# A change to a kernel

A Trainium2 kernel in raw Bass. Each change is traced through the code before it is run; then its result is given, and at the end why.

## The inputs

From the reference program:

~~~python
D_MODEL = 1024
BATCH = 1
SEQ = 256
DEPTH = 2
HEAD_DIM = 64
N_HEADS_A = 4
N_HEADS_B = 6
N_HEADS_C = 6
WIDTH_A = N_HEADS_A * HEAD_DIM
WIDTH_B = N_HEADS_B * HEAD_DIM
WIDTH_C = N_HEADS_C * HEAD_DIM
MIX_WIDTH = WIDTH_A + WIDTH_B + WIDTH_C
DIFF_DIM = HEAD_DIM // 2
ROPE_THETA = 500000.0
ROPE_FRACTION = 4
Q_BLOCK = 128
DILATED_CONFIGS = ((128, 1), (512, 4), (2048, 16))
SW_BLOCK = 64
GRID_W = 64
NA_ROWS_MAX = 8
NA_COLS = 16
D_FF_DENSE = 2816
N_EXPERTS = 8
TOP_K = 2
D_FF_EXPERT = 3584
N_DENSE = (DEPTH + 1) // 2
N_MOE = DEPTH // 2
DEEPNORM_ALPHA = (2 * DEPTH) ** 0.25
DEEPNORM_BETA = (8 * DEPTH) ** -0.25
LN_EPS = 1e-5
NEG = -1e30
kernel_name = 'hybrid_diff_dilated_natten_moe_encoder'
_drawn_inputs = setup_inputs
def setup_inputs(seed: int = 0) -> dict:
    key = jax.random.key(seed)
    ks = jax.random.split(key, 18)
    D = D_MODEL
    f32 = jnp.float32
    def nrm(k, shape, scale):
        return jax.random.normal(k, shape, f32) * scale
    col_scale = np.ones(3 * MIX_WIDTH, np.float32)
    off = 0
    for w in (WIDTH_A, WIDTH_B, WIDTH_C):
        col_scale[off + 2 * w: off + 3 * w] = DEEPNORM_BETA
        off += 3 * w
    return {
        'x': nrm(ks[0], (BATCH, SEQ, D), 1.0),
        'w_in': nrm(ks[1], (DEPTH, D, 3 * MIX_WIDTH), D ** -0.5) * jnp.asarray(col_scale),
        'w_out': nrm(ks[2], (DEPTH, MIX_WIDTH, D), MIX_WIDTH ** -0.5 * DEEPNORM_BETA),
        'beta_mix': 1.0 + nrm(ks[3], (DEPTH, MIX_WIDTH), 0.02),
        'diff_lambda': nrm(ks[4], (DEPTH, 4, DIFF_DIM), 0.1),
        'diff_norm_g': 1.0 + nrm(ks[5], (DEPTH, HEAD_DIM), 0.02),
        'na_rpb': nrm(ks[6], (DEPTH, N_HEADS_C, 2 * NA_ROWS_MAX - 1, 2 * NA_COLS - 1), 0.02),
        'ln1_g': 1.0 + nrm(ks[7], (DEPTH, D), 0.02),
        'ln1_b': nrm(ks[8], (DEPTH, D), 0.02),
        'ln2_g': 1.0 + nrm(ks[9], (DEPTH, D), 0.02),
        'ln2_b': nrm(ks[10], (DEPTH, D), 0.02),
        'ffn_w_gate': nrm(ks[11], (N_DENSE, D, D_FF_DENSE), D ** -0.5),
        'ffn_w_up': nrm(ks[12], (N_DENSE, D, D_FF_DENSE), D ** -0.5),
        'ffn_w_down': nrm(ks[13], (N_DENSE, D_FF_DENSE, D), D_FF_DENSE ** -0.5 * DEEPNORM_BETA),
        'moe_w_router': nrm(ks[14], (N_MOE, D, N_EXPERTS), D ** -0.5),
        'moe_w_gate': nrm(ks[15], (N_MOE, N_EXPERTS, D, D_FF_EXPERT), D ** -0.5),
        'moe_w_up': nrm(ks[16], (N_MOE, N_EXPERTS, D, D_FF_EXPERT), D ** -0.5),
        'moe_w_down': nrm(ks[17], (N_MOE, N_EXPERTS, D_FF_EXPERT, D), D_FF_EXPERT ** -0.5 * DEEPNORM_BETA),
    }
def setup_inputs(seed=0):
    import zlib
    import numpy as np
    out = dict(_drawn_inputs(seed))
    spreads = {}
    factors = {'beta_mix': 7.239, 'diff_lambda': 3.895, 'diff_norm_g': 8.0, 'na_rpb': 64.0}
    for name, (base, spread) in spreads.items():
        noise = np.random.default_rng([zlib.crc32(name.encode()), seed]).standard_normal(out[name].shape)
        drawn = base * np.exp(spread * noise) if base else spread * noise
        out[name] = __import__('jax').numpy.asarray(drawn.astype(out[name].dtype))
    for name, factor in factors.items():
        out[name] = (out[name] * factor).astype(out[name].dtype)
    return out
~~~

## The kernel

This version passes the check below. Parts that the changes do not touch are left out, as marked.

~~~python
from contextlib import ExitStack
import math
import numpy as np
import concourse.bass as bass
from concourse import mybir
P = 128
D = 1024
SEQ = 256
NT = SEQ // P
KT = D // P
DEPTH = 2
HD = 64
HA, HB, HC = 4, 6, 6
WA, WB, WC = HA * HD, HB * HD, HC * HD
# ... lines 15 to 18 left out
F_DENSE, F_EXP, NE = 2816, 3584, 8
# ... lines 20 to 23 left out
SMALL = P // 4
MAX_LARGE = min(NE, TOP * SEQ // (SMALL + 1))
CW = 512
# ... lines 27 to 31 left out
AX = mybir.AxisListType
QA, KA, VA = 0, WA, 2 * WA
QB, KB, VB = 3 * WA, 3 * WA + WB, 3 * WA + 2 * WB
QC, KC, VC = 3 * (WA + WB), 3 * (WA + WB) + WC, 3 * (WA + WB) + 2 * WC
# ... lines 36 to 41 left out
NH = 3
# ... lines 43 to 46 left out
U_OUT = D // 256
FFN_W = [CW] * (F_DENSE // CW) + [F_DENSE % CW]
U_FFN_COL = [2] * (F_DENSE // CW) + [1]
U_FFN = 2 * sum(U_FFN_COL) + F_DENSE // 256
BASE_IN = [0, U_IN + U_OUT + U_FFN]
BASE_OUT = [b + U_IN for b in BASE_IN]
BASE_FFN = BASE_OUT[0] + U_OUT
BASE_MOE = BASE_OUT[1] + U_OUT
WIDE = 2 * CW
NCH = 1 + (F_EXP - CW) // WIDE
PARTS = [2] + [4] * (NCH - 1)
HALVES_OF = [1] + [2] * (NCH - 1)
# ... lines 59 to 63 left out
GATHER_AT = 4
# ... lines 65 to 89 left out
TRIO, PAIR, REST = interleaved(2, 3), interleaved(1, 1), interleaved(0, 1)
U_TRIO, U_PAIR, U_REST = len(TRIO), len(PAIR), len(REST)
DUMMY = NE
AT_KEY, AT_LARGE, AT_TRIO, AT_PAIR, AT_REST = 24, 48, 49, 50, 51
# ... lines 94 to 158 left out
def encoder(nc, x, w_in, w_out, beta_mix, diff_lambda, diff_norm_g, na_rpb, ln1_g, ln1_b, ln2_g, ln2_b,
            ffn_w_gate, ffn_w_up, ffn_w_down, moe_w_router, moe_w_gate, moe_w_up, moe_w_down, table, out):
    ctx = ExitStack()
    with ctx:
        def sb(name, shape, dt=F32, scope=None):
            return (scope or ctx).enter_context(nc.sbuf_tensor(name, shape, dt))
        def sem(name):
            return ctx.enter_context(nc.semaphore(name))
        raw = sb("raw", [P, NR, UNIT])
# ... lines 168 to 175 stand in the diff
        tab = sb("tab", [P, TABLE_W])
        gain_a = sb("gain_a", [P, DEPTH, HD])
        router_parts = sb("router_parts", [P, KT, 2 * NE], F32R)
# ... lines 179 to 187 left out
        with ExitStack() as s:
            proj = sb("proj", [P, NT, QKV], scope=s)
            qk_hi = sb("qk_hi", [P, 2 * KT, SEQ], F32R, scope=s)
# ... lines 191 to 212 left out
        with ExitStack() as s:
            raw_last = sb("raw_last", [P, UNIT], scope=s)
            hT_hi = sb("hT_hi", [P, F_EXP // P, SEQ], F32R, scope=s)
            hT_lo = sb("hT_lo", [P, F_EXP // P, SEQ], F32R, scope=s)
            hid_last = sb("hid_last", [P, WIDE], scope=s)
# ... lines 218 to 232 left out
            first = sb("first", [P, NT, NE], scope=s)
# ... lines 234 to 236 left out
            gate = sb("gate", [P, 3, NT], scope=s)
# ... lines 238 to 243 left out
            order = sb("order", [P, NE], scope=s)
            place = sb("place", [P, NE], scope=s)
            counts = sb("counts", [P, 2], scope=s)
# ... lines 247 to 252 stand in the diff
            o, w = TABLE[name]
            v = tab[:, o:o + w]
            if len(shape) == 2:
                v = v.rearrange("p (a b) -> p a b", b=shape[1])
            return v
        ident = const("ident")
# ... lines 259 to 264 left out
        hi_done = sem("hi_done")
        lo_done = sem("lo_done")
        unit_used = sem("unit_used")
# ... lines 268 to 303 left out
        rstd_ready = sem("rstd_ready")
        ln_done = sem("ln_done")
        ln_half = sem("ln_half")
# ... lines 307 to 312 stand in the diff
        e_silu = sem("e_silu")
        e_hid = sem("e_hid")
        e_psum = sem("e_psum")
# ... lines 316 to 349 left out
        added = sem("added")
# ... lines 351 to 366 left out
        def gathers_behind(units):
            first = {-1 if units is REST else 0: 0}
# ... lines 369 to 383 left out
        def hidden_part(c, tt, h):
            at = TILE_AT[c] + 4 * h
            return (slice(None), slice(at, at + 4), slice(tt * P, (tt + 1) * P))
        def additions(units):
            adds = []
            for u, (who, i, kind, c, part) in enumerate(units):
# ... lines 390 to 392 left out
                    adds += [(spot + 1, 0, "S", i, q) for spot, quarters in scatter_units(units, i) for q in quarters]
            return [(u, who, i, q) for u, _, who, i, q in sorted(adds, key=lambda a: a[0:2])]
        def added_at(units, who, i, q):
# ... lines 396 to 401 stand in the diff
            pairs = [(h, h) for h in range(HA)] if kind == "a" else [(h, h + 1) for h in range(0, HB, 2)]
            GROUPS += [(seg, kind, qt, pair) for pair in pairs]
        NG = len(GROUPS)
        SEG_END = [max(i for i, g in enumerate(GROUPS) if g[0] == seg) + 1 for seg in range(len(SEGMENTS))]
# ... lines 406 to 420 left out
        QK_BANK = [2, 3, 0, 1, 2, 6, 7, 6]
        TOKEN_BANKS = (4, 5, 0, 1)
        MERGED_IN = {(10, 1): 0, (11, 1): 1}
# ... lines 424 to 429 stand in the diff
                return [(j, k) for j in range(4)]
            base, r = (4, k - 2) if k < 5 else (10, k - 5)
            if r < 2:
# ... lines 433 to 461 left out
        def _(sp):
            def load_tokens(tt):
                sp.dma_start(xtok[:, tt, :], x[0, tt * P:(tt + 1) * P, :]).then_inc(x_in[tt], 16)
            def load(n, src):
                if n >= NR:
                    sp.wait_ge(lo_done, n - NR + 1)
                fill(raw[:, n % NR, :], src, raw_in[n % NR], n == BASE_IN[0])
            def fill(to, src, landed, first):
                k = src.shape[1]
                to = to.rearrange("p (k n) -> p k n", k=k)
                if first:
                    sp.dma_start(to[:, 0:k // 2, :], src[:, 0:k // 2, :]).then_inc(first_in, 16)
                    sp.dma_start(to[:, k // 2:, :], src[:, k // 2:, :]).then_inc(landed, 16)
                else:
                    sp.dma_start(to, src).then_inc(landed, 16)
# ... lines 477 to 482 left out
            for l in range(DEPTH):
# ... lines 484 to 491 left out
                if l == 0:
                    cols = ffn_units(U_FFN_COL)
# ... lines 494 to 645 left out
        def _(act):
            act.dma_start(tab[:, 0:P], table[:, 0:P]).then_inc(ident_in, 16)
            def split_hi(n):
                act.wait_ge(raw_in[n % NR], 16 * (n // NR + 1))
                if n >= NH:
                    act.wait_ge(unit_used, n - NH + 1)
                nc.scalar.activation(w_hi[:, n % NH, :], raw[:, n % NR, :], ACT.Copy).then_inc(hi_done, 1)
            HALVES = (slice(0, UNIT // 2), slice(UNIT // 2, UNIT))
            def first_split_hi(n):
                act.wait_ge(first_in, 16)
                nc.scalar.activation(w_hi[:, n % NH, HALVES[0]], raw[:, n % NR, HALVES[0]], ACT.Copy).then_inc(first_hi, 1)
                act.wait_ge(raw_in[0], 16)
                nc.scalar.activation(w_hi[:, n % NH, HALVES[1]], raw[:, n % NR, HALVES[1]], ACT.Copy).then_inc(hi_done, 1)
            def static_split(n):
                if n < BASE_MOE:
                    split_hi(n)
            def transposed(rnd, tt):
                for half in range(2):
                    g = 2 * tt + half
                    act.wait_ge(t_psum, 4 * rnd + g + 1)
                    nc.scalar.activation(xT_hi[:, 4 * half:4 * half + 4, tt * P:(tt + 1) * P],
                                         bank[:, TOKEN_BANKS[g], :].rearrange("p (k t) -> p k t", t=P), ACT.Copy).then_inc(t_hi, 1)
            def qk_group(l, k):
                act.wait_ge(qk_psum, 8 * l + k + 1)
                nc.scalar.activation(qk_part(qk_hi, k), qk_psum_part(k), ACT.Copy).then_inc(qk_hi_in, 1)
            def merged_group(l, m):
                act.wait_ge(m_psum, N_MERGED * l + m + 1)
                nc.scalar.activation(merged_part(qk_hi, m), merged_psum_part(m), ACT.Copy).then_inc(m_hi, 1)
            def proj_copy(l, u, tt):
# ... lines 675 to 677 left out
                else:
                    act.wait_ge(unit_used, BASE_IN[l] + u + 1)
                nc.scalar.activation(proj[:, tt, j * CW:(j + 1) * CW], bank[:, 6 + tt, :],
                                     ACT.Copy).then_inc(proj_in, 1)
            def exps(l, a):
# ... lines 683 to 687 left out
                for i in range(2):
                    at = sum_column(kind, heads, i)
                    src = bank[:, 2 * (ga % 2) + i, 0:SEQ] if kind == "a" else score[:, ga % 2, i, :]
# ... lines 691 to 695 left out
            def prob_copy(l, a):
# ... lines 697 to 701 left out
                nc.scalar.activation(probT[:, ga % 2, 0:n, :], bank[:, 4, 0:n * P].rearrange("p (n q) -> p n q", q=P),
                                     ACT.Copy).then_inc(p_in, 1)
            def next_operand(rnd, n):
# ... lines 705 to 735 stand in the diff
                    transposed(0, 0)
                    act.dma_start(tab[:, P:], table[:, P:]).then_inc(consts_in, 16)
                    first_split_hi(0)
# ... lines 739 to 764 left out
                static_split(BASE_OUT[l] + 2)
# ... lines 766 to 774 left out
                static_split(BASE_OUT[l] + NH)
                merged_group(l, 3)
                prob_copy(l, 19)
                static_split(BASE_OUT[l] + 1 + NH)
                merged_group(l, 4)
# ... lines 780 to 786 stand in the diff
            act.wait_ge(led, 1)
            leader = act.value_load(lead[0:1, 0:1], min_val=0, max_val=NE - 1)
            act.wait_ge(pieces_in, 16 * NE)
            act.wait_ge(unit_used, BASE_MOE - NH + 1)
            nc.scalar.activation(w_hi[:, BASE_MOE % NH, HALVES[0]], first_piece(act.snap(leader * PIECE)), ACT.Copy).then_inc(first_hi, 1)
            act.wait_ge(diff_ready, 1)
            nc.scalar.activation(e_diff[:], top[:, 1, :], ACT.Exp).then_inc(diff_exped, 1)
            nc.scalar.activation(lam_exp[:], lam_exp[:], ACT.Silu)
# ... lines 795 to 798 left out
            def large_split(at, load, o, off, use):
                j, m = load[at[o]], BASE_MOE + o
                if o == 0 and at is LARGE_AT["trio"]:
                    act.wait_ge(block_in[0], 16)
                    nc.scalar.activation(w_hi[:, m % NH, HALVES[1]], block_buffer(0)[:, HALVES[1]], ACT.Copy).then_inc(hi_done, 1)
                    return
                act.wait_ge(block_in[j % NRE], 16 * (j // NRE + 1) + use)
                if o >= NH:
                    act.wait_ge(unit_used, BASE_MOE + at[o - NH] + 1 + off)
                elif at is LARGE_AT["trio"]:
                    act.wait_ge(unit_used, m - NH + 1)
                else:
                    act.wait_ge(unit_used, BASE_MOE + off)
                nc.scalar.activation(w_hi[:, m % NH, :], block_buffer(j), ACT.Copy).then_inc(hi_done, 1)
            def gathered_rows(item):
                act.wait_ge(rows_psum, item + 1)
                nc.scalar.activation(xg[:], bank[:, 5, 0:D // 4], ACT.Copy).then_inc(rows_in, 1)
            def gathered(item):
                act.wait_ge(gather_psum, item + 1)
                nc.scalar.activation(xs[:].rearrange("p (g a) j -> p a g j", a=2),
                                     bank[:, 5, D // 4:D // 2].rearrange("p (a g j) -> p a g j", a=2, j=SMALL),
                                     ACT.Copy).then_inc(g_in, 1)
            def small_half(c, kind, cs, used):
                act.wait_ge(unit_used, used)
# ... lines 823 to 826 left out
                nc.scalar.activation(hid_s[P // 2:P, c % 2, :], bank[P // 2:P, 6 if kind == "gate" else 7, :],
                                     ACT.Copy).then_inc(s_half, 1)
            def small_gate(c, cs):
                act.wait_ge(s_gate, cs + (c + 1))
                h = hid_s[0:SMALL * HALVES_OF[c], c % 2, :]
                nc.scalar.activation(h, h, ACT.Silu).then_inc(s_silu, 1)
            def small_hidden(c, cs):
                act.wait_ge(s_psum, cs + (c + 1))
                n = HALVES_OF[c]
                nc.scalar.activation(hs[:, TILE_AT[c]:TILE_AT[c] + 4 * n, :].rearrange("p (h k) j -> p k h j", h=n),
                                     bank[:, 5, 0:4 * n * SMALL].rearrange("p (k h j) -> p k h j", h=n, j=SMALL),
                                     ACT.Copy).then_inc(s_in, 1)
            def large_gate(c, tt, gb, eb, used):
                if tt == 0:
                    act.wait_ge(half_done, gb + (2 * c + 1))
                else:
                    act.wait_ge(unit_used, used)
# ... lines 844 to 846 left out
                nc.scalar.activation(hid_of[tt][:, 0:n * CW].rearrange("p (h n) -> p h n", h=n),
                                     bank[:, 2 * tt:2 * tt + n, :], ACT.Silu).then_inc(e_silu, 1)
            def large_hidden_hi(c, tt, h, eb):
                act.wait_ge(e_psum, eb + (group_number(c, tt, h) + 1))
                nc.scalar.activation(hT_hi[hidden_part(c, tt, h)],
                                     bank[:, 4, :].rearrange("p (k t) -> p k t", t=P), ACT.Copy).then_inc(e_hi, 1)
# ... lines 853 to 855 left out
            def run_units(units, at, load, off, use, large, small):
# ... lines 857 to 863 left out
                for u, (who, i, kind, c, part) in enumerate(units):
                    n = BASE_MOE + u
                    before = units[u - 1] if u else None
                    group = hidden_group(kind, c, part) if who == "L" else None
# ... lines 868 to 911 left out
        def _(dve):
# ... lines 913 to 929 left out
            def static_split(n):
                if n < BASE_MOE:
                    split_lo(n)
# ... lines 933 to 1009 left out
            def heads_out(l, seg):
                kind, qt = SEGMENTS[seg]
                c0, w, b0 = {"a": (QA, WA, 0), "b": (QB, WB, WA), "c": (QC, WC, WA + WB)}[kind]
                at = qt * WA if kind == "a" else 0
                return qt, c0, w, b0, bank[:, 5, at:at + w].rearrange("p (h d) -> p h d", d=HD)
            def squares(l, seg):
                qt, c0, w, b0, o = heads_out(l, seg)
# ... lines 1017 to 1022 left out
            def merge_a(l, seg):
                qt, c0, w, b0, o = heads_out(l, seg)
# ... lines 1025 to 1031 left out
                nc.vector.tensor_tensor(m, oa[:], rms_a[:].unsqueeze(2).broadcast_to([P, HA, HD]),
                                        ALU.mult).then_inc(merged, 1)
            def merge(l, seg):
                qt, c0, w, b0, o = heads_out(l, seg)
# ... lines 1036 to 1040 left out
                nc.vector.tensor_tensor(m, o, r.unsqueeze(2).broadcast_to([P, n, HD]), ALU.mult).then_inc(o_read, 1)
                dve.wait_ge(o_read, l * NSEG + seg + 1)
                mf = proj[:, qt, c0:c0 + w]
                nc.vector.tensor_tensor(mf, mf, row[:, b0:b0 + w], ALU.mult).then_inc(merged, 1)
            def norm_sums(ln, tt, v, banks=None, unit=0, between=None):
                for h in range(2):
                    vh = v[:, h * CW:(h + 1) * CW]
                    if banks:
# ... lines 1049 to 1051 left out
                        else:
                            dve.wait_ge(unit_used, unit + 1)
# ... lines 1054 to 1060 left out
                nc.vector.tensor_scalar(var_eps[:, tt:tt + 1], mean_var[:, tt, 1:2], EPS, None,
                                        ALU.add).then_inc(var_ready, 1)
            def normalise(ln, tt, v, gains):
# ... lines 1064 to 1068 left out
                nc.vector.scalar_tensor_tensor(v, v, rstd[:, tt:tt + 1], gains[:, 1, :],
                                               ALU.mult, ALU.add).then_inc(ln_done, 1)
            def normalise_halves(ln, tt, v, gains, between=None):
# ... lines 1072 to 1074 left out
                for h in halves:
                    link(nc.vector.scalar_tensor_tensor(v[:, h], v[:, h], mean_var[:, tt, 0:1], gains[:, 0, h],
                                                        ALU.subtract, ALU.mult))
                dve.wait_ge(rstd_ready, ln * NT + tt + 1)
                for h, ready in zip(halves, (ln_half, ln_done)):
                    nc.vector.scalar_tensor_tensor(v[:, h], v[:, h], rstd[:, tt:tt + 1], gains[:, 1, h],
                                                   ALU.mult, ALU.add).then_inc(ready, 1)
                if between:
                    between()
            def norm_and_operand(ln, banks, n, rnd):
# ... lines 1085 to 1087 left out
                norm_sums(ln, 1, xtok[:, 1, :], banks, n, None if router_next else lambda: transposed(rnd, 0))
                normalise_halves(ln, 1, xtok[:, 1, :], acc, (lambda: transposed(rnd, 0)) if router_next else None)
                transposed(rnd, 1)
# ... lines 1091 to 1122 stand in the diff
                    transposed(0, 0)
                    first_split_lo(0)
                    split_lo(1)
                    transposed(0, 1)
                    split_lo(2)
                for u in range(U_IN):
                    for tt in range(NT):
                        if (u, tt) == (1, 1):
# ... lines 1131 to 1133 left out
                            static_split(BASE_IN[l] + NH)
# ... lines 1135 to 1164 left out
                static_split(BASE_OUT[l] + 2)
# ... lines 1166 to 1172 left out
                static_split(BASE_OUT[l] + NH)
                merge(l, 5)
                static_split(BASE_OUT[l] + 1 + NH)
# ... lines 1176 to 1182 stand in the diff
            for tt in range(NT):
                for ch in range(2):
                    c = slice(ch * CW, (ch + 1) * CW)
                    nc.vector.tensor_scalar(acc[:, tt, c], xtok[:, tt, c], ALPHA, None,
                                            ALU.mult).then_inc(added, ADDED_0 // 4)
# ... lines 1188 to 1192 left out
            nc.vector.tensor_scalar(place[:], e8, -float(2 * NE), None, ALU.add)
            dve.wait_ge(logit_psum, 1)
            link(nc.vector.tensor_reduce(logit[:], bank[:, 6, 0:NT * 2 * NE].rearrange("p (t b e) -> p t e b", b=2, e=NE),
                                         AX.X, ALU.add))
# ... lines 1197 to 1214 left out
            nc.vector.tensor_scalar(lead[:], counts[:, 0:1], float(2 * NE), None, ALU.add).then_inc(led, 1)
# ... lines 1216 to 1243 left out
            nc.vector.tensor_tensor(top[:, 1, :], top[:, 1, :], top[:, 0, :], ALU.subtract).then_inc(diff_ready, 1)
            leader = dve.value_load(lead[0:1, 0:1], min_val=0, max_val=NE - 1)
            dve.wait_ge(first_hi, 2)
            nc.vector.tensor_tensor(w_lo[:, BASE_MOE % NH, HALVES[0]], first_piece(dve.snap(leader * PIECE)),
                                    w_hi[:, BASE_MOE % NH, HALVES[0]].bitcast(F32), ALU.subtract).then_inc(first_lo, 1)
# ... lines 1249 to 1340 left out
            def run_units(units, at, load, off, off_l, large, small, done):
# ... lines 1342 to 1346 left out
                def add_outputs(u):
                    which = {}
                    for k, (v, who, i, q) in enumerate(adds):
                        if v != u:
                            continue
                        if (who, i) not in which:
                            row = dve.snap(n_large + (small + i) + AT_KEY) if who == "S" else fix(large + i)
                            which[who, i] = dve.value_load(work[0:1, bass.ds(row, 1)], min_val=0,
                                                           max_val=DUMMY if who == "S" else NE - 1)
                        same = [a[3] for a in adds[0:k]]
# ... lines 1357 to 1361 left out
                for u, (who, i, kind, c, part) in enumerate(units):
                    used = off + (BASE_MOE + u + 1)
                    group = hidden_group(kind, c, part) if who == "L" else None
# ... lines 1365 to 1424 left out
        def _(pe):
# ... lines 1426 to 1438 left out
            def operand(rnd, src, ready, after=0):
                def transposed(tt):
                    transpose_tile(rnd, tt, lambda kt: src(tt, kt), lambda half: ready(tt, half))
                def high_ready(tt, half):
                    pe.wait_ge(t_hi, 4 * rnd + 2 * tt + half + 1)
                def low_ready(tt, half):
                    pe.wait_ge(t_lo, 4 * rnd + 2 * tt + half + 1)
                transposed(0)
                return (high_ready, low_ready), transposed, after
            def column_units(n, group, parts, width, xh, xl, tts, b0, off=0, tile_ready=None, next_tile=None,
                             after=0, halves=False):
                for tt in tts:
                    for g, part in enumerate(group):
                        if tile_ready:
                            tile_ready[0](tt, part)
                        if tt == tts[0] and halves:
                            pe.wait_ge(first_hi, 2)
                        elif tt == tts[0]:
                            pe.wait_ge(hi_done, n + g + 1 + off)
                        slot = (n + g) % NH
                        nk = KT // parts
                        wh = w_hi[:, slot, :].rearrange("p (k n) -> p k n", k=nk)
                        wl = w_lo[:, slot, :].rearrange("p (k n) -> p k n", k=nk)
                        t = slice(tt * P, (tt + 1) * P)
                        o = bank[:, b0 + tt, 0:width]
                        for k in range(nk):
                            kt = part * nk + k
                            if tt == tts[0] and halves and k == nk // 2:
                                pe.wait_ge(hi_done, n + g + 1 + off)
                            if tile_ready:
                                nc.tensor.matmul(o, xh[:, kt, t], wh[:, k, :], start=kt == 0, stop=False)
                            else:
                                with_hi(o, xh[:, kt, t], xl[:, kt, t], wh[:, k, :], kt == 0)
                        if tile_ready:
                            tile_ready[1](tt, part)
                            for k in range(nk):
                                nc.tensor.matmul(o, xl[:, part * nk + k, t], wh[:, k, :], start=False, stop=False)
                        if tt == tts[0]:
                            pe.wait_ge(lo_done, n + g + 1 + off)
                        for k in range(nk):
                            kt = part * nk + k
                            ins = nc.tensor.matmul(o, xh[:, kt, t], wl[:, k, :], start=False, stop=kt == KT - 1)
                        if tt == tts[-1]:
                            ins.then_inc(unit_used, 1)
                        if next_tile and g == after and tt != tts[-1]:
                            next_tile(tt + 1)
            def row_units(n, group, last, xh, xl, tts, banks, off=0, tile_ready=None, next_tile=None,
                          after=0):
                for tt in tts:
                    for g, i in enumerate(group):
                        if tile_ready:
                            tile_ready(tt, i * 4 // KT)
                        if tt == tts[0]:
                            pe.wait_ge(hi_done, n + g + 1 + off)
                        slot = (n + g) % NH
                        wh = w_hi[:, slot, :].rearrange("p (k n) -> p k n", k=4)
                        wl = w_lo[:, slot, :].rearrange("p (k n) -> p k n", k=4)
                        t = slice(tt * P, (tt + 1) * P)
                        for ch in range(2):
                            for k in range(2):
                                with_hi(bank[:, banks[2 * tt + ch], :], xh[:, 2 * i + k, t], xl[:, 2 * i + k, t],
                                        wh[:, 2 * k + ch, :], i == 0 and k == 0)
                        if tt == tts[0]:
                            pe.wait_ge(lo_done, n + g + 1 + off)
                        for ch in range(2):
                            for k in range(2):
                                ins = nc.tensor.matmul(bank[:, banks[2 * tt + ch], :], xh[:, 2 * i + k, t],
                                                       wl[:, 2 * k + ch, :], start=False, stop=i == last and k == 1)
                            if i == last and (tt, ch) != (tts[-1], 1):
                                ins.then_inc(bank_done, 1)
                        if tt == tts[-1]:
# ... lines 1510 to 1557 stand in the diff
                nk = KT // 2
                slot, t, o = n % NH, slice(tt * P, (tt + 1) * P), bank[:, b + tt, :]
                wh = w_hi[:, slot, :].rearrange("p (k n) -> p k n", k=nk)
                wl = w_lo[:, slot, :].rearrange("p (k n) -> p k n", k=nk)
                if tt == 0 and n == 0:
                    pe.wait_ge(first_hi, 1)
                elif tt == 0:
                    pe.wait_ge(hi_done, n + 1)
                for k in range(nk):
                    kt = part * nk + k
                    if tt == 0 and n == 0 and k == nk // 2:
                        pe.wait_ge(hi_done, n + 1)
                    if low_ready:
                        nc.tensor.matmul(o, xT_hi[:, kt, t], wh[:, k, :], start=kt == 0, stop=False)
# ... lines 1572 to 1579 left out
                if tt == 0:
                    pe.wait_ge(lo_done, n + 1)
                for k in range(nk):
                    kt = part * nk + k
                    ins = nc.tensor.matmul(o, xT_hi[:, kt, t], wl[:, k, :], start=False, stop=kt == KT - 1)
                if tt == NT - 1:
                    ins.then_inc(unit_used, 1)
                elif part == 1:
                    ins.then_inc(proj_psum, 1)
            def out_half(l, i, tt, middle=None):
                n, last = BASE_OUT[l] + i, U_OUT - 1
                slot, t = n % NH, slice(tt * P, (tt + 1) * P)
                wh = w_hi[:, slot, :].rearrange("p (k n) -> p k n", k=4)
                wl = w_lo[:, slot, :].rearrange("p (k n) -> p k n", k=4)
                if tt == 0:
                    pe.wait_ge(hi_done, n + 1)
# ... lines 1596 to 1603 left out
                if tt == 0:
                    pe.wait_ge(lo_done, n + 1)
# ... lines 1606 to 1611 left out
                if tt == NT - 1:
                    ins.then_inc(unit_used, 1)
# ... lines 1614 to 1653 left out
            def prob_transposes(l, a):
# ... lines 1655 to 1666 left out
                for j in range(NT * prob_matrices(kind)):
                    i, kt = j // NT, j % NT
# ... lines 1669 to 1689 left out
            for l in range(DEPTH):
                tile_ready, next_tile, after = operand(
                    2 * l, token_tile,
                    lambda tt, half: (pe.wait_ge((ln_half, ln_done)[half], 2 * NT * l + tt + 1 - NT) if l
# ... lines 1694 to 1744 left out
                pe.wait_ge(m_lo, N_MERGED * l + 5)
                out_half(l, 2, 1)
                out_half(l, 3, 1)
# ... lines 1748 to 1754 stand in the diff
                                     start=True, stop=True)
            pe.wait_ge(wr_split, 2)
            tile_ready, next_tile, _ = making
            def logits_hi(tt):
                for kt in range(KT):
                    if kt % (KT // 2) == 0:
                        tile_ready[0](tt, kt // (KT // 2))
                    nc.tensor.matmul(bank[:, 6, tt * 2 * NE:(tt + 1) * 2 * NE], xT_hi[:, kt, tt * P:(tt + 1) * P],
                                     router_parts[:, kt, :], start=kt == 0, stop=False)
            def logits_lo(tt):
                for kt in range(KT):
                    if kt % (KT // 2) == 0:
                        tile_ready[1](tt, kt // (KT // 2))
                    ins = nc.tensor.matmul(bank[:, 6, tt * 2 * NE:tt * 2 * NE + NE], xT_lo[:, kt, tt * P:(tt + 1) * P],
                                           router_parts[:, kt, 0:NE], start=False, stop=kt == KT - 1)
# ... lines 1770 to 1793 left out
            pe.wait_ge(added, ADDED_0)
# ... lines 1795 to 1840 left out
            def large_columns(m, c, part, off_l, bank_free, ends, middle):
                slot, nk, nh = m % NH, KT // PARTS[c], HALVES_OF[c]
                wh = w_hi[:, slot, :].rearrange("p (k n) -> p k n", k=nk)
                wl = w_lo[:, slot, :].rearrange("p (k n) -> p k n", k=nk)
                for tt in range(NT):
# ... lines 1846 to 1850 left out
                    for k in range(nk):
                        kt = part * nk + k
# ... lines 1853 to 1856 left out
                    for h in range(nh):
                        for k in range(nk):
                            kt = part * nk + k
# ... lines 1860 to 1890 left out
            def scatter(q):
                tt, ch = q // 2, q % 2
                half = slice(ch * 2 * SMALL, (ch + 1) * 2 * SMALL)
                nc.tensor.matmul(bank[:, SCATTER_BANKS[q], :], selT[half, tt, :], yo[half, :],
                                 start=True, stop=True).then_inc(scatter_psum, 1)
            def run_units(units, load, off, off_l, use, large, small, done):
# ... lines 1897 to 1924 left out
                for u, (who, i, kind, c, part) in enumerate(units):
                    m = BASE_MOE + ahead[u]
                    group = hidden_group(kind, c, part) if who == "L" else None
# ... lines 1928 to 1934 left out
                    if who == "L" and kind == "gate":
                        def bank_free(tt):
                            if c > 0:
                                pe.wait_ge(e_hid, gb + (2 * (c - 1) + tt + 1))
                            else:
                                pe.wait_ge(added, done + (added_at(units, "L", i - 1, 2 * tt + 1) if i else 0))
# ... lines 1941 to 1944 left out
                    elif who == "L" and kind == "up":
                        def bank_free(tt):
                            pe.wait_ge(e_silu, gb + (2 * c + tt + 1))
                        large_columns(m, c, part, off_l, bank_free, last_part(kind, c, part), None)
                    elif who == "L" and c < N_DOWN - 2:
                        def bank_free(tt, half):
                            if c == 0:
                                pe.wait_ge(e_hid, gb + (2 * (NCH - 1) + tt + 1))
# ... lines 1953 to 2031 left out
~~~

## The check

Each version is built for the chip and then run in the instruction-level simulator with its race detector on. The run must end, and the outputs must be finite and agree with the reference within bounds. A version can fail by a data race, a semaphore race, a deadlock, NaN or inf, wrong values, a read of memory that it has not written, or a refusal by the build. The simulator fills memory that was never written with NaN and refuses most reads of bytes that still belong to an earlier tile.

## Change 1, to the kernel above

~~~diff
--- before.py
+++ after.py
@@ -168,8 +168,8 @@
         w_hi = sb("w_hi", [P, NH, UNIT], F32R)
         w_lo = sb("w_lo", [P, NH, UNIT], F32R)
         xtok = sb("xtok", [P, NT, D])
-        xT_hi = sb("xT_hi", [P, KT, SEQ], F32R)
-        xT_lo = sb("xT_lo", [P, KT, SEQ], F32R)
+        xT = sb("xT", [P, KT, 2, SEQ], F32R)
+        xT_hi, xT_lo = xT[:, :, 0, :], xT[:, :, 1, :]
         row = sb("row", [P, D])
         acc = sb("acc", [P, NT, D])
         hid = row[:].rearrange("p (t n) -> p t n", t=NT)
@@ -247,6 +247,8 @@
             work_f = sb("work_f", [P, WORK_W], scope=s)
             lead = sb("lead", [P, 1], I32, scope=s)
         hid_of = (row, hid_last)
+        gateT = row[:].rearrange("p (j s) -> p j s", s=SEQ)
+        upT = hid_last[:].rearrange("p (j s) -> p j s", s=SEQ)
         bank = ctx.enter_context(nc.psum_tensor("bank", [P, 8, CW], F32))
         rpb_dram = nc.dram_tensor("rpb_scratch", [DEPTH, 2, HC, 6, P], F32)
         def const(name, *shape):
@@ -307,6 +309,8 @@
         silu_done = sem("silu_done")
         hid_done = sem("hid_done")
         h_psum = sem("h_psum")
+        tile_done = sem("tile_done")
+        tile_read = sem("tile_read")
         h_hi = sem("h_hi")
         h_lo = sem("h_lo")
         half_done = sem("half_done")
@@ -396,6 +400,12 @@
             return [a[1:] for a in additions(units)].index((who, i, q)) + 1
         def ffn_units(w_col):
             return [(c, kind, part, n) for c, n in enumerate(w_col) for kind in ("gate", "up") for part in range(n)]
+        def ffn_tiles(c):
+            return FFN_W[c] // P
+        def tiles_before(c, kind):
+            return sum(2 * ffn_tiles(d) for d in range(1, c)) + (ffn_tiles(c) if kind == "up" else 0)
+        def ends_before(c, kind):
+            return sum(2 * (ffn_tiles(d) - 1) for d in range(1, c)) + (ffn_tiles(c) - 1 if kind == "up" else 0)
         SEGMENTS = [("a", 0), ("a", 1), ("b", 0), ("b", 1), ("c", 0), ("c", 1)]
         GROUPS = []
         for seg, (kind, qt) in enumerate(SEGMENTS):
@@ -424,6 +434,7 @@
         MIXED_BANKS = (7, 6, 0, 1)
         FFN_BANKS = (2, 3, 0, 1)
         GATE, UP = 2, 0
+        TILE_BANKS = {"gate": (6, 7, 2, 3), "up": (0, 1, 4, 5)}
         N_MERGED = 5
         def qk_tiles(k):
             if k < 2:
@@ -705,31 +716,37 @@
                 transposed(rnd, 0)
                 static_split(n + NH)
                 transposed(rnd, 1)
-            def hidden_hi(c, w, cb, tts, off_c=0):
-                act.wait_ge(h_psum, cb + c + 1 + off_c)
-                for tt in tts:
-                    n = w[c] // P
-                    b = 4 + tt if len(tts) > 1 else 4 + c % 2
-                    ins = nc.scalar.activation(hT_hi[:, 4 * c:4 * c + n, tt * P:(tt + 1) * P],
-                                               bank[:, b, 0:w[c]].rearrange("p (k t) -> p k t", t=P), ACT.Copy)
+            def hidden_hi(c):
+                n = ffn_tiles(c)
+                at = slice(4 * c, 4 * c + n)
+                if c == 0:
+                    act.wait_ge(h_psum, 1)
+                    for tt in range(NT):
+                        ins = nc.scalar.activation(hT_hi[:, at, tt * P:(tt + 1) * P],
+                                                   bank[:, 4 + tt, :].rearrange("p (k t) -> p k t", t=P), ACT.Copy)
+                else:
+                    act.wait_ge(hid_done, c + 1)
+                    ins = nc.scalar.activation(hT_hi[:, at, :], gateT[:, 0:n, :], ACT.Copy)
                 ins.then_inc(h_hi, 1)
-            def gate_up(ub, w, w_col, cb, tts, split, off=0, off_c=0):
-                cols = ffn_units(w_col)
+            def gate_up(ub):
+                cols = ffn_units(U_FFN_COL)
                 for u, (c, kind, part, parts) in enumerate(cols):
                     n = ub + u
-                    if kind == "gate" and part == parts - 1:
-                        act.wait_ge(unit_used, n + 1 + off)
-                        if cb + c > 0:
-                            act.wait_ge(h_psum, cb + c + off_c)
-                        for tt in tts:
-                            ins = nc.scalar.activation(hid[:, tt, 0:w[c]], bank[:, GATE + tt, 0:w[c]], ACT.Silu)
+                    if c == 0 and kind == "gate" and part == parts - 1:
+                        act.wait_ge(unit_used, n + 1)
+                        for tt in range(NT):
+                            ins = nc.scalar.activation(hid[:, tt, :], bank[:, GATE + tt, :], ACT.Silu)
                         ins.then_inc(silu_done, 1)
-                        if c > 0:
-                            hidden_hi(c - 1, w, cb, tts, off_c)
-                    split(n + NH)
+                    static_split(n + NH)
+                    if c > 0 and kind == "gate" and part == 0:
+                        hidden_hi(c - 1)
+                    if c > 0 and kind == "gate" and part == parts - 1:
+                        act.wait_ge(tile_read, tiles_before(c, "up"))
+                        g = gateT[:, 0:ffn_tiles(c), :]
+                        nc.scalar.activation(g, g, ACT.Silu).then_inc(silu_done, 1)
                 n = ub + len(cols)
-                split(n + NH)
-                hidden_hi(len(w) - 1, w, cb, tts, off_c)
+                static_split(n + NH)
+                hidden_hi(len(FFN_W) - 1)
                 return n
             for l in range(DEPTH):
                 if l == 0:
@@ -780,7 +797,7 @@
                 static_split(BASE_OUT[l] + 2 + NH)
                 next_operand(2 * l + 1, BASE_OUT[l] + U_OUT - 1)
                 if l == 0:
-                    n = gate_up(BASE_FFN, FFN_W, U_FFN_COL, 0, range(NT), static_split)
+                    n = gate_up(BASE_FFN)
                     for i in range(1, F_DENSE // 256 - 1):
                         static_split(n + i + NH)
                     next_operand(2 * (l + 1), BASE_FFN + U_FFN - 1)
@@ -1091,32 +1108,53 @@
                 if n + NH < BASE_MOE:
                     dve.wait_ge(lo_done, n + NH)
                     split_lo(n + NH)
-            def hidden_lo(c, w, cb, tts, off_c=0):
-                dve.wait_ge(h_hi, cb + c + 1 + off_c)
-                for tt in tts:
-                    n = w[c] // P
-                    b = 4 + tt if len(tts) > 1 else 4 + c % 2
-                    at = (slice(None), slice(4 * c, 4 * c + n), slice(tt * P, (tt + 1) * P))
-                    ins = nc.vector.tensor_tensor(hT_lo[at], bank[:, b, 0:w[c]].rearrange("p (k t) -> p k t", t=P),
-                                                  hT_hi[at].bitcast(F32), ALU.subtract)
+            def hidden_lo(c):
+                dve.wait_ge(h_hi, c + 1)
+                n = ffn_tiles(c)
+                if c == 0:
+                    for tt in range(NT):
+                        at = (slice(None), slice(0, n), slice(tt * P, (tt + 1) * P))
+                        ins = nc.vector.tensor_tensor(hT_lo[at], bank[:, 4 + tt, :].rearrange("p (k t) -> p k t", t=P),
+                                                      hT_hi[at].bitcast(F32), ALU.subtract)
+                else:
+                    at = slice(4 * c, 4 * c + n)
+                    ins = nc.vector.tensor_tensor(hT_lo[:, at, :], gateT[:, 0:n, :], hT_hi[:, at, :].bitcast(F32), ALU.subtract)
                 ins.then_inc(h_lo, 1)
-            def gate_up(ub, w, w_col, cb, tts, split, off=0, off_c=0):
-                cols = ffn_units(w_col)
+            def read_tiles(c, kind, to, used):
+                n = ffn_tiles(c)
+                for j in range(n):
+                    if j < n - 1:
+                        dve.wait_ge(tile_done, ends_before(c, kind) + j + 1)
+                    else:
+                        dve.wait_ge(unit_used, used)
+                    nc.vector.tensor_reduce(to[:, j, :], bank[:, TILE_BANKS[kind][j], :].rearrange("p (h s) -> p s h", h=2),
+                                            AX.X, ALU.add).then_inc(tile_read, 1)
+            def gate_up(ub):
+                cols = ffn_units(U_FFN_COL)
                 for u, (c, kind, part, parts) in enumerate(cols):
                     n = ub + u
-                    if part == parts - 1 and kind == "up":
-                        dve.wait_ge(unit_used, n + 1 + off)
-                        dve.wait_ge(silu_done, cb + c + 1 + off_c)
-                        for tt in tts:
-                            ins = nc.vector.tensor_tensor(hid[:, tt, 0:w[c]], hid[:, tt, 0:w[c]],
-                                                          bank[:, UP + tt, 0:w[c]], ALU.mult)
+                    if c == 0 and kind == "up" and part == parts - 1:
+                        dve.wait_ge(unit_used, n + 1)
+                        dve.wait_ge(silu_done, 1)
+                        for tt in range(NT):
+                            ins = nc.vector.tensor_tensor(hid[:, tt, :], hid[:, tt, :], bank[:, UP + tt, :], ALU.mult)
                         ins.then_inc(hid_done, 1)
-                    split(n + NH)
-                    if part == parts - 1 and kind == "gate" and c > 0:
-                        hidden_lo(c - 1, w, cb, tts, off_c)
+                    if c > 0 and kind == "gate" and part == 0:
+                        hidden_lo(c - 1)
+                    if c > 0 and kind == "gate" and part == parts - 1:
+                        dve.wait_ge(h_lo, c)
+                        read_tiles(c, "gate", gateT, n + 1)
+                    if c > 0 and kind == "up" and part == parts - 1:
+                        dve.wait_ge(hid_done, c)
+                        read_tiles(c, "up", upT, n + 1)
+                        dve.wait_ge(tile_read, tiles_before(c + 1, "gate"))
+                        dve.wait_ge(silu_done, c + 1)
+                        g = gateT[:, 0:ffn_tiles(c), :]
+                        nc.vector.tensor_tensor(g, g, upT[:, 0:ffn_tiles(c), :], ALU.mult).then_inc(hid_done, 1)
+                    static_split(n + NH)
                 n = ub + len(cols)
-                split(n + NH)
-                hidden_lo(len(w) - 1, w, cb, tts, off_c)
+                static_split(n + NH)
+                hidden_lo(len(FFN_W) - 1)
                 return n
             for l in range(DEPTH):
                 if l == 0:
@@ -1176,7 +1214,7 @@
                 merged_group(l, 4)
                 norm_and_operand(2 * l, MIXED_BANKS, BASE_OUT[l] + U_OUT - 1, 2 * l + 1)
                 if l == 0:
-                    n = gate_up(BASE_FFN, FFN_W, U_FFN_COL, 0, range(NT), static_split)
+                    n = gate_up(BASE_FFN)
                     for i in range(1, F_DENSE // 256 - 2):
                         static_split(n + i + NH)
                     norm_and_operand(1, FFN_BANKS, BASE_FFN + U_FFN - 1, 2)
@@ -1510,48 +1548,58 @@
                             ins.then_inc(unit_used, 1)
                         if next_tile and g == after and tt != tts[-1]:
                             next_tile(tt + 1)
-            def feed_forward(ub, w, w_col, cb, xh, xl, tts, off=0, off_c=0, first=None, gathering=None, last_added=None):
-                def transposes(c):
-                    pe.wait_ge(hid_done, cb + c + 1 + off_c)
-                    if cb + c > 0:
-                        pe.wait_ge(h_lo, cb + c + off_c)
-                    for tt in tts:
-                        b = 4 + tt if len(tts) > 1 else 4 + c % 2
-                        for k in range(w[c] // P):
-                            ins = nc.tensor.transpose(bank[:, b, k * P:(k + 1) * P], hid[:, tt, k * P:(k + 1) * P], ident)
-                    ins.then_inc(h_psum, 1)
-                at = 0
-                for c, parts in enumerate(w_col):
-                    for kind in ("gate", "up"):
-                        if cb + c > 0:
-                            pe.wait_ge(silu_done if kind == "gate" else hid_done, cb + c + off_c)
-                        if c == 0 and kind == "up" and last_added is not None:
-                            pe.wait_ge(added, last_added)
-                        b0 = GATE if kind == "gate" else UP
-                        if at == 0 and first:
-                            column_units(ub, range(parts), parts, w[c], xh, xl, tts, b0, off, *first)
-                        else:
-                            for part in range(parts):
-                                column_units(ub + at + part, [part], parts, w[c], xh, xl, tts, b0, off)
-                        at += parts
-                        if kind == "gate" and c > 0:
-                            transposes(c - 1)
-                n_rows = sum(w) // 256
-                def bank_free(tt, half):
-                    if tt == 1:
-                        pe.wait_ge(hid_done, cb + len(w) + off_c)
-                for group in row_groups(n_rows, tts):
+            def first_transposes():
+                pe.wait_ge(hid_done, 1)
+                for tt in range(NT):
+                    for k in range(4):
+                        ins = nc.tensor.transpose(bank[:, 4 + tt, k * P:(k + 1) * P], hid[:, tt, k * P:(k + 1) * P], ident)
+                ins.then_inc(h_psum, 1)
+            def tile_units(n, c, kind, part, parts):
+                tiles, nk = ffn_tiles(c), KT // parts
+                wh = w_hi[:, n % NH, :].rearrange("p (k n) -> p k n", k=nk)
+                wl = w_lo[:, n % NH, :].rearrange("p (k n) -> p k n", k=nk)
+                pe.wait_ge(hi_done, n + 1)
+                for j in range(tiles):
+                    if part == 0 and c > 1:
+                        pe.wait_ge(tile_read, tiles_before(c - 1, kind) + j + 1)
+                    elif part == 0 and kind == "gate":
+                        pe.wait_ge(silu_done, 1)
+                    elif part == 0:
+                        pe.wait_ge(*((hid_done, 1) if j < 2 else (h_lo, 1)))
+                    for k in range(nk):
+                        kt = part * nk + k
+                        nc.tensor.matmul(bank[:, TILE_BANKS[kind][j], :], wh[:, k, j * P:(j + 1) * P],
+                                         xT[:, kt, :, :].rearrange("p h s -> p (h s)"), start=kt == 0, stop=False)
+                pe.wait_ge(lo_done, n + 1)
+                for j in range(tiles):
+                    for k in range(nk):
+                        kt = part * nk + k
+                        ins = nc.tensor.matmul(bank[:, TILE_BANKS[kind][j], 0:SEQ], wl[:, k, j * P:(j + 1) * P], xT_hi[:, kt, :],
+                                               start=False, stop=kt == KT - 1)
+                    if j == tiles - 1:
+                        ins.then_inc(unit_used, 1)
+                    elif part == parts - 1:
+                        ins.then_inc(tile_done, 1)
+            def feed_forward(ub, first):
+                cols = ffn_units(U_FFN_COL)
+                for u, (c, kind, part, parts) in enumerate(cols):
+                    if u == 0:
+                        column_units(ub, range(parts), parts, CW, xT_hi, xT_lo, range(NT), GATE, 0, *first)
+                    elif c == 0 and kind == "up":
+                        column_units(ub + u, [part], parts, CW, xT_hi, xT_lo, range(NT), UP)
+                    elif c > 0:
+                        tile_units(ub + u, c, kind, part, parts)
+                    if (c, kind, part) == (1, "gate", 0):
+                        first_transposes()
+                n_rows = F_DENSE // 256
+                for group in row_groups(n_rows, range(NT)):
                     i = group[0]
                     if i == 0:
-                        pe.wait_ge(silu_done, cb + len(w) + off_c)
-                    if i in (0, n_rows - 1 - (n_rows - 1) % 2):
-                        pe.wait_ge(h_lo, cb + (len(w) - 1 if i == 0 else len(w)) + off_c)
-                    row_units(ub + at + i, group, n_rows - 1, hT_hi, hT_lo, tts, FFN_BANKS, off,
-                              bank_free if i == 0 else None)
-                    if i == 0:
-                        transposes(len(w) - 1)
-                    if gathering and i == GATHER_AT:
-                        gathering()
+                        pe.wait_ge(tile_read, tiles_before(len(FFN_W) - 1, "gate"))
+                        pe.wait_ge(h_lo, len(FFN_W) - 1)
+                    if n_rows - 1 in group:
+                        pe.wait_ge(h_lo, len(FFN_W))
+                    row_units(ub + len(cols) + i, group, n_rows - 1, hT_hi, hT_lo, range(NT), FFN_BANKS)
             def row_groups(n, tts):
                 return [[i] for i in range(n)] if len(tts) == 1 else [[i] for i in range(n - 2)] + [[n - 2, n - 1]]
             def column_half(n, part, tt, b, middle=None, low_ready=None):
@@ -1748,7 +1796,7 @@
                 making = operand(2 * l + 1, token_tile,
                                  lambda tt, half: pe.wait_ge((ln_half, ln_done)[half], 2 * NT * l + tt + 1), 1)
                 if l == 0:
-                    feed_forward(BASE_FFN, FFN_W, U_FFN_COL, 0, xT_hi, xT_lo, range(NT), first=making)
+                    feed_forward(BASE_FFN, making)
             def idle_products(count):
                 for _ in range(count):
                     nc.tensor.matmul(bank[:, IDLE_BANK, :], qk_hi[:, 0, 0:P], qk_hi[:, 0:2, :].rearrange("p k t -> p (k t)"),
~~~

### Trace

1. Hunks in order.
- `xT` becomes one [P, 8, 2, 256] F32R buffer; `xT_hi` and `xT_lo` are its slices.
- `gateT` views `row` and `upT` views `hid_last`, each as [P, 4, 256].
- Semaphores `tile_done` and `tile_read` are new.
- `ffn_tiles`, `tiles_before` and `ends_before` are counting helpers.
- `TILE_BANKS` gives gate 6,7,2,3 and up 0,1,4,5.
- ACT: `hidden_hi` and `gate_up` are rewritten.
- DVE: `hidden_lo` and `gate_up` are rewritten, `read_tiles` is new.
- PE: `first_transposes` and `tile_units` are new; `feed_forward` is rewritten, without `bank_free` and the later transposes.
- Three call sites shrink.

2. Counts. `FFN_W` is five 512s and one 256, so `ffn_tiles` is 4,4,4,4,4,2. The columns are u=0..21: chunk c≤4 has u=4c..4c+3, and chunk 5 has gate u=20 and up u=21. `tiles_before` gives (1,gate)=0, (1,up)=4, (2,gate)=8, (5,gate)=32, (5,up)=34, (6,gate)=36; the conditional never evaluates `FFN_W[6]`. `ends_before` gives 0, 3, 6, ..., (5,gate)=24, (5,up)=25. PE raises `tile_done` for `j < tiles - 1` in the last part: 3 per kind for chunks 1 to 4, 1 for chunk 5. The totals agree with the waits.

3. Are the new operands legal? The stationary `wh[:, k, j*P:(j+1)*P]` is 128 columns. The moving `xT[:, kt, :, :]` is 512 contiguous columns. The output is one full fp32 bank. Slots fit: 4×512 and, for chunk 5, 8×256 are both 2048 elements. The product has features on partitions and tokens along the row, which is the layout of `hT_hi`. Columns 0:256 hold w_hi·x_hi and 256:512 hold w_hi·x_lo; the `wl` products add to 0:SEQ. `start=kt == 0` clears bits once per bank, and only one group is open in each bank. `tensor_reduce` over "p s h" adds the halves from a single PSUM input. The arithmetic closes.

4. Does `stop=True` on only half the columns matter? The Trainium skill's PSUM page says `last_mm` has no observable effect, and `logits_lo` stops over a narrower range than `logits_hi` in the same way. No fault follows.

5. First trip of the tiles, u=4 (chunk 1 gate, part 0). PE waits `silu_done` 1, so the ACT reads of banks 2,3 are over. Banks 6,7 held the mixing output, which DVE consumed before the token operand existed. PE then runs `first_transposes` after `hid_done` 1, into banks 4,5. These were TOKEN_BANKS; the low-ready waits of the first column unit precede this. ACT at u=4 splits unit 7 and waits `h_psum` 1; DVE then waits `h_hi` 1. No cycle appears: unit 4's low part was made at DVE's u=1.

6. u=5. DVE waits `h_lo` 1 before writing `gateT`, which covers the transposes' reads of `row` through `h_psum`, `h_hi`, `h_lo`. It reads tiles at `tile_done` 1,2,3 and then at `unit_used`. ACT waits `tile_read` 4 and applies Silu in place, raising `silu_done` to 2. DVE's reads come before its own `static_split`, and ACT's split needs only its load and unit 5 used, so neither blocks the other.

7. u=6 and 7 (chunk 1 up). PE waits `hid_done` 1 for banks 0,1 and `h_lo` 1 for banks 4,5. DVE fills `upT`, waits `tile_read` 8 and `silu_done` 2, multiplies, and sets `hid_done` 2. ACT's `hidden_hi(1)` waits `hid_done` 2. The next write of `gateT` waits `h_lo` 2, which follows `h_hi` 2. `upT` is rewritten only after `hid_done` c.

8. Middle trip, chunk 3: gate tile j waits `tile_read` 16-8+j+1 = 9+j, the read of that same bank in chunk 2. Up tile j waits 13+j. Both are exact.

9. Last trip, then the down projection. `FFN_BANKS = (2, 3, 0, 1)`, so `row_units` writes banks 2,3 for tt=0 and banks 0,1 for tt=1, with start on i=0, k=0. Chunk 5's up tiles lie in `TILE_BANKS["up"][0:2]`, banks 0 and 1. DVE reads them at u=21, raising `tile_read` to 35 and 36. What makes the first row unit wait for 36?
- `pe.wait_ge(tile_read, tiles_before(len(FFN_W) - 1, "gate"))` is tile_read ≥ 32, the end of chunk 4.
- `pe.wait_ge(h_lo, len(FFN_W) - 1)` is h_lo ≥ 5, raised by `hidden_lo(4)`, which DVE issues at u=20, before the u=21 reads.
- `row_units` waits `hi_done` and `lo_done` for unit BASE_FFN+22. DVE makes that low part by `static_split(n + NH)` at u=19, also earlier.
- It waits only at `tt == tts[0]`, and the call passes no `tile_ready`.

The old `bank_free`, which waited on the last `hid_done` for tt=1, is gone. Nothing orders row unit 22's tt=1 matmuls in banks 0,1 after DVE's reductions of those banks.

10. Does some other edge cover it? Unit 22's low split comes before, unit 23's follows the gate reads of u=20, and only unit 24's follows the u=21 reads. Unit 22 is already too early. Banks 2,3 are safe, since chunk 5 uses only two tiles per kind and the chunk 4 gate reads are within 32. PE does run the tt=0 products first, so by time the DVE reads probably finish; that is delay and not a semaphore edge. The PSUM page requires two engines on one bank and quadrant to be semaphore-guarded.

11. Remaining places. The last group waits `h_lo` 6, and rows 0..8 use hT tiles 0..17, covered by `h_lo` 5. `h_psum` now stops at 1; whether a loader of `row` for layer 1 waits for more is in left-out lines. `hid_last` belongs to the second scope, and which first-scope tensor shares its bytes, and whether it is loaded early for layer 1, is left out too. The verdict does not use either.

12. Weighing. The column tiles are well ordered, and the values should come out right in simulated time. The unordered pair of step 9 exists on every schedule: DVE's `tensor_reduce` of banks 0 and 1 for chunk 5 up against PE's first writes of the down projection at tt=1. A race detector that follows semaphore edges should report it. A hang through the unseen waits on `h_psum` ranks lower. The forecast is a data race.

Verdict before the run: it fails with a data race (chance of passing: 7 in 100).

### Result

The version failed with a data race.

~~~text
PsumBankConflict: PSUM bank conflict (core 0): PE WRITE(bank) and the earlier DVE READ(bank) both use PSUM bank 0, partitions 0-31, and nothing orders them: the earlier instruction is DVE instruction #236 and engine PE is only synchronized with DVE instructions through #232.
Prior Instruction I-4555 : DVE TensorReduce wait:S[tile_done]>=26 out=[dt.float32@hid_last_set:[[1024, 128], [1, 256]]] in=[dt.float32@bank_set:[[4096, 128], [1, 256], [256, 2]]] op=AluOpType.add axis=AxisListType.X  update:S[tile_read]++1
Current Instruction I-8340 :  PE Matmult out=[dt.float32@bank_set:[[4096, 128], [1, 512]]] in=[dt.float32r@w_hi_set+4096:[[6144, 128], [1, 512]], dt.float32r@hT_hi_set+128:[[7168, 128], [1, 128]]] start_tensor_calc=True stop_tensor_calc=False tile_size=(128, 128) tile_position=(0, 0) 
~~~

## Trying a fix

Step 9 found this. DVE's read with `tile_done` >= 26 is chunk 5's first up tile (`ends_before` 25, plus 1); the PE write from `hT_hi_set+128` is the first row unit at tt=1. Its last cover, `bank_free`, must return, now on `tile_read` 36.

~~~diff
--- before.py
+++ after.py
@@ -1593,4 +1593,7 @@
                         first_transposes()
                 n_rows = F_DENSE // 256
+                def bank_free(tt, half):
+                    if tt == 1:
+                        pe.wait_ge(tile_read, tiles_before(len(FFN_W), "gate"))
                 for group in row_groups(n_rows, range(NT)):
                     i = group[0]
@@ -1600,5 +1603,6 @@
                     if n_rows - 1 in group:
                         pe.wait_ge(h_lo, len(FFN_W))
-                    row_units(ub + len(cols) + i, group, n_rows - 1, hT_hi, hT_lo, range(NT), FFN_BANKS)
+                    row_units(ub + len(cols) + i, group, n_rows - 1, hT_hi, hT_lo, range(NT), FFN_BANKS, 0,
+                              bank_free if i == 0 else None)
             def row_groups(n, tts):
                 return [[i] for i in range(n)] if len(tts) == 1 else [[i] for i in range(n - 2)] + [[n - 2, n - 1]]
~~~

`tiles_before(6, "gate")` is 36, the total number of raises, and both chunk 5 up reads precede it. They need only PE work already issued, so the wait adds no cycle. Banks 0 and 1 are then ordered before the first tt=1 product. The main risk is hidden: a left-out load of `row` for layer 1 may still wait for more than `h_psum` 1, or may race with the new readers of `gateT` and `upT`. Chance of passing: 66 in 100.

The patched version passed the check.

The run confirms that `tile_read` 36 before tt=1 closes the race and that the layer 1 risk guessed at from left-out lines does not fail this check; the patched version was not run on a chip. It cures the fault. The forecast's "need only PE work already issued" is too narrow: the `upT` reads also follow `hid_done` 5, which follows ACT's `silu_done` 5. Given up: bank 0, free at 35, also waits for 36.

## Why change 1 failed

The deciding rule is in the Trainium skill's PSUM page: accesses by two engines to one bank and quadrant need a semaphore between them. On a chip an overlap raises an error and spoils data. The tt=0 products only delay the writes of banks 0 and 1; they do not order them after DVE's reads. Before the change, `bank_free` waited for the last `hid_done` ahead of tt=1, which placed DVE's last reads of banks 0 and 1 first.

The trace in hindsight. The forecast of a data race was right. Step 9 decided it, and step 10 rightly ruled out the low splits of units 22 and 23 as cover.

Step 5's claim about banks 6 and 7 rests partly on left-out lines. Step 11 left open `h_psum` in layer 1 and the bytes under `hid_last`. The patched version changes neither, so its pass indicates that neither fails this check. The failing result alone does not settle them.

To carry over. When a rewrite lays out one phase's results anew in PSUM and drops a bank-free wait, even where the last results stay in the same banks, list the next phase's first writes per bank and find the edge that puts each after the last reader of that bank: a wait for the count which that reader raises, or for a later signal that follows it.
